# A change to a kernel

A Trainium2 kernel in raw Bass. Each change is traced through the code before it is run; then its result is given, and at the end why.

## The inputs

From the reference program:

~~~python
D_MODEL = 2048
BATCH = 1
SEQ = 256
DEPTH = 2
N_A_LAYERS = DEPTH // 2
N_B_LAYERS = DEPTH - N_A_LAYERS
HEAD_DIM = 128
ROT_DIM = HEAD_DIM // 4
ROPE_THETA = 500000.0
NORM_EPS = 1e-6
NEG_INF = -1e30
A_PATTERNS = ((128, 1), (512, 4), (2048, 16))
N_A_GROUPS = len(A_PATTERNS)
A_HEADS = 8
A_GROUP_WIDTH = A_HEADS * HEAD_DIM
A_QKV_WIDTH = N_A_GROUPS * 3 * A_GROUP_WIDTH
BAND_BLOCK = 128
B_HEADS = 8
B_QK_WIDTH = B_HEADS * 2 * HEAD_DIM
B_V_DIM = 2 * HEAD_DIM
B_V_WIDTH = B_HEADS * B_V_DIM
Q_BLOCK = 128
D_FF = 4 * D_MODEL
N_MOD = 6
kernel_name = "yoco_dilated_diffattn_adaln_trunk"
~~~

The reference program's inputs, by name, type and shape:

~~~text
x: float32 [1, 256, 2048]
c: float32 [1, 2048]
positions: int32 [1, 256]
ada_w: float32 [2, 2048, 12288]
ada_b: float32 [2, 12288]
norm_g: float32 [2, 2, 2048]
a_w_qkv: float32 [1, 2048, 9216]
a_q_gain: float32 [1, 3, 128]
a_k_gain: float32 [1, 3, 128]
a_w_o: float32 [1, 1024, 2048]
kv_ada_w: float32 [2048, 4096]
kv_ada_b: float32 [4096]
kv_norm_g: float32 [2048]
kv_w_k: float32 [2048, 2048]
kv_w_v: float32 [2048, 2048]
kv_k_gain: float32 [2, 128]
b_w_q: float32 [1, 2048, 2048]
b_q_gain: float32 [1, 2, 128]
b_lambda: float32 [1, 4, 128]
b_subln_g: float32 [1, 256]
b_w_o: float32 [1, 2048, 2048]
mlp_w1: float32 [2, 2048, 8192]
mlp_w2: float32 [2, 8192, 2048]
~~~

## The kernel

This version passes the check below. Parts that the changes do not touch are left out, as marked.

~~~python
import math
from contextlib import ExitStack
import numpy as np
import concourse.bass as bass
from concourse import mybir
P = 128
SEQ = 256
T = SEQ // P
D = 2048
KT = D // P
NC = 512
PK = 2
PIECES = KT // PK
# ... lines 14 to 20 left out
ROT = 32
HALF = ROT // 2
EPS = 1e-6
NEG = -1e30
SCALE = float(HD) ** -0.5
LAM_INIT = 0.8 - 0.6 * math.exp(-0.3)
LAYERS = 2
MAPS = 4
V_C, V_G = 0, 1
(S_SHIFT_T0, S_SCALE_T0, S_SHIFT_M0, S_SCALE_M0, S_SHIFT_T1, S_SCALE_T1, S_SHIFT_KV, S_SCALE_KV, S_SHIFT_M1,
 S_SCALE_M1) = range(10)
GATES = 4
GATE = 10
SECTIONS = (S_SHIFT_M0, S_SCALE_M0, GATE + 0, GATE + 1, S_SHIFT_T1, S_SCALE_T1, S_SHIFT_KV, S_SCALE_KV, S_SCALE_M1,
            GATE + 2, S_SHIFT_M1, GATE + 3)
GAIN_OF = {S_SCALE_T0: 0, S_SCALE_M0: 1, S_SCALE_T1: 2, S_SCALE_KV: 4, S_SCALE_M1: 3}
def dots_until(*sections):
    return (2 + max(SECTIONS.index(x) + 1 for x in sections)) * KT
ALU = mybir.AluOpType
ACT = mybir.ActivationFunctionType
F32 = mybir.dt.float32
F32R = mybir.dt.float32r
BF16 = mybir.dt.bfloat16
I32 = mybir.dt.int32
class Count:
    def __init__(self):
        self.n = 0
    def up(self, k=1):
        self.n += k
        return self.n
class Counts(dict):
    def __missing__(self, name):
        self[name] = Count()
        return self[name]
def half_banks(i, half):
    if i:
        return half % 2
    return (1, 0, 1, 0, 2, 1)[half - 2]
def cols(i, size):
    return slice(i * size, (i + 1) * size)
def after(*lists, first=0):
# ... lines 62 to 70 stand in the diff
ADA_GATE = after((1, 3, 5, 7), (0, 2, 4, 6), (0, 2, 4, 6))
# ... lines 72 to 79 stand in the diff
    with ctx:
        def sb(name, shape, dt=F32):
            return ctx.enter_context(nc.sbuf_tensor(name, shape, dt))
        sems = {}
        def sem(name):
            if name not in sems:
                sems[name] = ctx.enter_context(nc.semaphore(name))
            return sems[name]
        sb("pad", [P, 96])
        with nc.sbuf_tensor("w_lo", [P, SLOTS, PK * NC], F32R) as w_lo:
            pass
        w_raw = sb("w_raw", [P, SLOTS, PK * NC])
        w_hi = sb("w_hi", [P, SLOTS, PK * NC], F32R)
        ada_raw = sb("ada_raw", [P, ADA_SLOTS, D])
        c_row = sb("c_row", [P, D])
        gate = sb("gate", [P, 4, NC])
        xs = sb("xs", [P, T, D])
        work = sb("work", [P, 2 * D])
        hT = sb("hT", [P, 2, KT, T * P], F32R)
        st_a = sb("st_a", [P, T * NC])
        st_b = sb("st_b", [P, T * NC])
        st_x = sb("st_x", [P, T * NC])
        pT = sb("pT", [P, 2, 3 * P])
        masks = sb("masks", [P, 4, 3 * P], BF16)
        gain_rot = sb("gain_rot_sb", [P, 10, ROT])
        gain_cols = sb("gain_cols_sb", [P, 10])
        subg = sb("subg_sb", [P, 2 * HD])
        ident = sb("ident", [P, P])
        ones = sb("ones", [P, P])
        vec = sb("vec", [P, 6, KT])
        c_act = sb("c_act", [P, KT])
        modc = sb("modc", [P, 10, KT])
        biasc = sb("biasc", [P, GATE + GATES, KT])
        gate_cols = sb("gate_cols", [P, GATES, 32])
        gate_turned = sb("gate_turned", [P, GATES, 32])
        cos8 = sb("cos8", [P, T * MAPS, ROT])
        sin8 = sb("sin8", [P, T * MAPS, 2, HALF])
        small = sb("small", [P, 64])
        ssq = sb("ssq", [P, 8])
        rms = sb("rms", [P, 8])
        rstd = sb("rstd", [P, 8])
# ... lines 121 to 156 left out
        vv = sb("vv", [P, T, NC])
# ... lines 158 to 165 left out
        main = [[ctx.enter_context(nc.psum_tensor(f"main{p}{t}", [P, NC], F32)) for t in range(T)] for p in range(2)]
        tr = [ctx.enter_context(nc.psum_tensor(f"tr{b}", [P, NC], F32)) for b in range(2)]
        sc = ctx.enter_context(nc.psum_tensor("sc", [P, NC], F32))
        ov = ctx.enter_context(nc.psum_tensor("ov", [P, NC], F32))
# ... lines 170 to 207 left out
        seq_v, seq_a, seq_g = sem("seq_v"), sem("seq_a"), sem("seq_g")
# ... lines 209 to 215 left out
        def _(sp):
# ... lines 217 to 222 left out
            def ada_piece():
# ... lines 224 to 236 left out
            def chunk(ch, pieces=PIECES, ada=(), then={}):
                for j in range(pieces):
                    weight_piece()
                    if (ch, j) in ada:
                        ada_piece()
                    if j in then:
                        then[j]()
# ... lines 244 to 251 left out
            for j in range(PIECES):
# ... lines 253 to 257 left out
                if j == 0:
                    sp.dma_start(pos_i[:, :], pos_in).then_inc(small_in, 16)
                    sp.dma_start(st_a[:, 0:NC], lamb_in.partition_broadcast(P)).then_inc(small_in, 16)
# ... lines 261 to 269 left out
            for ch in range(4):
                chunk(ch, PIECES // 2, after((2, 3)) + ADA_WO, gate_steps.get(ch, {}))
# ... lines 272 to 277 left out
            for ch in range(4):
                chunk(ch, ada=ADA_Q)
            gate_steps = {2: {3: lambda: gate_write(2), 6: lambda: gate_read(2, 4 + 16)}}
            for ch in range(12):
                chunk(ch, ada=[(c - 4, j) for c, j in ADA_Q] + ADA_V, then=gate_steps.get(ch, {}))
# ... lines 283 to 291 left out
            rows = out.rearrange("(t p) d -> p t d", p=P)
            for c in range(3):
                sp.wait_ge(x_done, 4 + 16 + 4 + 12 + c + 1)
                sp.dma_start(rows[:, :, cols(c, NC)], xs[:, :, cols(c, NC)]).then_inc(stored, 16)
            for t in range(T):
                sp.wait_ge(*((x_half, 4), (x_done, 4 + 16 + 4 + 16))[t])
                sp.dma_start(rows[:, t, cols(3, NC)], xs[:, t, cols(3, NC)]).then_inc(stored, 16)
            sp.wait_ge(stored, 5 * 16)
        @block.tensor
        def _(pe):
# ... lines 302 to 308 left out
            def gemm(par, pairs, hi, lo, side=None, ready=None):
                claim_main(par)
                for j in range(pairs):
# ... lines 312 to 316 left out
                    for k in range(PK):
                        kt = PK * j + k
                        wc = slice(k * NC, (k + 1) * NC)
                        for t in range(T):
                            acc_ps, tc = main[par][t], slice(t * P, (t + 1) * P)
                            pe.matmul(acc_ps[:, :], hi[:, kt, tc], w_hi[:, s, wc], start=(kt == 0), stop=False)
                            pe.matmul(acc_ps[:, :], hi[:, kt, tc], w_lo[:, s, wc], start=False, stop=False)
                            last = pe.matmul(acc_ps[:, :], lo[:, kt, tc], w_hi[:, s, wc], start=False,
                                             stop=(kt == PK * pairs - 1))
# ... lines 326 to 328 left out
            def piece(par, pairs, hi, lo, j, s, tiles):
                for k in range(PK):
                    kt, wc = PK * j + k, cols(k, NC)
                    for t in tiles:
# ... lines 333 to 335 left out
                        last = pe.matmul(acc_ps[:, :], lo[:, kt, tc], w_hi[:, s, wc], start=False,
                                         stop=(kt == PK * pairs - 1))
# ... lines 338 to 350 left out
            def gemm_leave(par, pairs, hi, lo, side=None, units=True):
                claim_main(par)
                for j in range(pairs - HOLD):
                    piece(par, pairs, hi, lo, j, next_piece(), range(T)).then_inc(mm_done, 1)
# ... lines 355 to 357 left out
                for j in range(pairs - HOLD, pairs):
                    held.append((j, next_piece()))
                    last = piece(par, pairs, hi, lo, *held[-1], (0,))
                last.then_inc(tile_done, 1)
                for j, s in held:
                    piece(par, pairs, hi, lo, j, s, (1,)).then_inc(mm_done, 1)
                    if units and j == pairs - 2:
# ... lines 365 to 367 left out
            def gemm_arrive(par):
# ... lines 369 to 372 left out
                for j in range(HOLD):
                    held.append((j, next_piece()))
# ... lines 375 to 409 left out
            def build(pairs=PIECES, source=None, modulate=True, ahead=4, between=0):
                first, made, made_split = [n["tr0"].n, n["tr1"].n], [0], n["split"].n
                n["split"].up(pairs if modulate else 0)
# ... lines 413 to 423 left out
                def ready(j):
                    if modulate:
                        pe.wait_ge(hT_split, made_split + j + 1)
                    else:
                        late = between if j >= pairs - 2 else 0
                        pe.wait_ge(tr_free[j % 2], first[j % 2] + j // 2 + 2 + late)
                for _ in range(ahead):
                    transposes()
                return {j: [transposes] for j in range(pairs - ahead)}, ready
# ... lines 433 to 470 left out
                    for i in range(2):
                        wait_pt(i, later[i])
                        last = pv(i, HD, 2 * HD * i, (2 * pair + i) * HD)
                    last.then_inc(ov_full, 1)
                return step
            def pv_head(h, back, later=0):
                def step():
                    pe.wait_ge(ov_free, n["ov"].up())
                    values_ready(1, back)
                    wait_pt(h, later)
                    pv(h, 2 * HD, 0, h * 2 * HD).then_inc(ov_full, 1)
                return step
            def attn_a(par, back):
                pt = [[p_transposes(i, 2 * pair + i, p_done, "p") for i in range(2)] for pair in range(2)]
                return ({m: [scores(m)] for m in range(MAPS)},
                        {0: pt[0], 1: [pv_pair(0, par, back)], 2: pt[1], 3: [pv_pair(1, par, back)]})
            def attn_b(q0, back):
                pt = [p_transposes(h, 2 * h, mix_done, "mix") for h in range(2)]
                return ({m: [scores(m, q0)] for m in range(MAPS)},
                        {1: pt, 2: [pv_head(0, back)], 4: [pv_head(1, back, back)]})
            def also(side, *others):
                side = {j: list(steps) for j, steps in side.items()}
                for other in others:
                    for j, steps in other.items():
                        side[j] = side.get(j, []) + list(steps)
                return side
            def all_of(*sides):
                for side in sides:
                    for j in sorted(side):
                        for step in side[j]:
                            step()
            head_claim = {}
            def head_transposes(j, source=None):
                def step():
                    claim_tr(j % 2)
                    head_claim[j] = n[f"tr{j % 2}"].n
                    if source is None:
                        pe.wait_ge(staged, n["staged"].up())
                        last = pair_transposes(j % 2, lambda k, t: stx[:, j % 2, (t * PK + k) * P:(t * PK + k + 1) * P])
                    else:
# ... lines 511 to 518 stand in the diff
                    s = next_piece()
                    if c == 0:
                        pe.wait_ge(tr_free[j % 2], head_claim[j] + 1)
                    piece(c, pairs, hT_hi, hT_lo, j, s, range(T)).then_inc(mm_done, 1)
                    for step in side.get(i, ()):
                        step()
            qk = {3: [qk_transposes]}
            pe.sem_inc(mm_done, SLOTS)
            pe.wait_ge(consts, 2)
            pe.wait_ge(vec_in, 16)
            claim_tr(0)
            pe.transpose(tr[0][:, 0:96], cols_in[0:96, :], ident[0:96, 0:96]).then_inc(vec_full, 1)
            def spread_c():
                for q in range(4):
                    for k in range(4):
                        last = pe.matmul(c_banks[q][:, cols(k, P)], c_act[:, 4 * q + k:4 * q + k + 1].to_broadcast([P, P]),
                                         ident[:, :], start=True, stop=True)
                    last.then_inc(c_wide, 1)
            def first_transposes(j):
                claim_tr(j % 2)
                pe.wait_ge(staged, n["staged"].up())
                pair_transposes(j % 2, lambda k, t: stx[:, j % 2, (t * PK + k) * P:(t * PK + k + 1) * P]
                                ).then_inc(hT_full, 1)
            def first_piece(j, part):
                if j == 0 and part < 2:
                    claim_main(1 - part)
                if j == 0 and part == 2:
                    pe.wait_ge(x_sq, 4)
                if part == 0:
                    pe.wait_ge(modulated, j + 1)
                fills, s = divmod(n["w"].n, SLOTS)
                n["w"].up()
                pe.wait_ge(raw_in[s], 16 * (fills + 1))
                banks = (main[1], main[0], (sc, ov))[part]
                for k in range(PK):
                    for t in range(T):
                        last = pe.matmul(banks[t][:, :], stb[:, j % 2, cols(k * T + t, P)], w_raw[:, s, cols(k, NC)],
                                         start=(j == 0 and k == 0), stop=(j == PIECES - 1 and k == PK - 1))
                last.then_inc(mm_done, 1)
            pe.wait_ge(c_ready, 1)
            spread_c()
            for j in range(2):
                first_transposes(j)
            for j in range(PIECES):
                for part in range(3):
                    first_piece(j, part)
                if j + 2 < PIECES:
                    first_transposes(j + 2)
            n["split"].up(PIECES)
            h = (PIECES, hT_hi, hT_lo)
            def group(g, last):
                if g:
                    gemm(1, *h, side=also(attn_a(1, 1)[1], qk))
                    gemm(0, *h, side=qk)
                    gemm(1, *h)
                else:
                    gemm(1, *h, side={1: [qk_transposes], 5: [qk_transposes]})
                scores_, values_ = attn_a(0, 1)
                gemm(0, *h, side=also(scores_, qk))
                early = {}
                if last:
                    ahead = attn_a(1, 0)[0]
                    early = {5: ahead[0],
                             6: [*ahead[1], head_transposes(0), head_transposes(1)],
                             7: ahead[2]}
                gemm(1, *h, side=also(values_, qk, early))
                if not last:
                    gemm(0, *h, side=attn_a(1, 1)[0])
            for g in range(GROUPS):
                group(g, g == GROUPS - 1)
            scores_, values_ = attn_a(1, 1)
# ... lines 590 to 596 stand in the diff
                gemm_arrive(0)
                def hidden():
                    pe.wait_ge(read_out[0], n["ro0"].n + 1)
                    for kp in range(2):
                        claim_tr(kp)
                        pair_transposes(kp, lambda k, t: sta[:, t, (PK * kp + k) * P:(PK * kp + k + 1) * P]
                                        ).then_inc(mid_full, 1)
                def half_chunk(i, half):
                    at = half_banks(i, half)
                    if at == 2:
                        claim_tr(0)
                        claim_tr(1)
                    else:
                        claim_main(at)
                    gemm_turned((main[0], main[1], tr)[at], {2: [hidden]} if i == 0 and half == 2 else None)
                def block(i):
                    turned = [n["tr0"].n + 1, n["tr1"].n + 1]
                    made = n["mid"].n - (0 if i else 2)
                    def mid_ready(j):
                        if i == 0 and j < 2:
                            pe.wait_ge(tr_free[j], turned[j] + 1)
                        else:
                            pe.wait_ge(mid_split, made + j + 1)
                    for half in range(2, PIECES):
                        half_chunk(i, half)
                    n["mid"].up(PIECES if i else PIECES - 2)
                    gemm(0, PIECES, mid_hi, mid_lo, ready=mid_ready)
                    for c in range(1, 3):
                        gemm(c % 2, PIECES, mid_hi, mid_lo)
                    if i == 3:
                        gemm_leave(1, PIECES, mid_hi, mid_lo, units=not final)
                    else:
                        gemm(1, PIECES, mid_hi, mid_lo)
                        for half in range(2):
                            half_chunk(i + 1, half)
                for i in range(4):
                    block(i)
            mlp(False)
            gemm_arrive(0)
            for ch in range(1, 4):
                gemm(ch % 2, *h, side=qk)
            kept_split = n["split"].n
            n["split"].up(PIECES)
            gemm(0, *h, side=qk, ready=lambda j: pe.wait_ge(hT_split, kept_split + j + 1))
            gemm(1, *h, side=qk)
            def heads(kt, t):
                return head_out[:, kt // 2, t, (kt % 2) * P:(kt % 2 + 1) * P]
            for u in range(1, 4):
                scores_, values_ = attn_b((u - 1) * MAPS, 1)
                gemm(0, *h, side=scores_)
                last_unit = attn_b(3 * MAPS, 0)
                early = {5: last_unit[0][0], 6: [*last_unit[0][1], head_transposes(0, heads), head_transposes(1, heads)],
                         7: last_unit[0][2]} if u == 3 else {}
                gemm(1, *h, side=also(values_, qk, early))
            def head_done(j):
                def step():
                    pe.wait_ge(ov_free, n["ov"].n + j - 6)
                    head_transposes(j, heads)()
                return step
            scores_, values_ = last_unit
            scores_[3][0]()
# ... lines 658 to 665 stand in the diff
        @block.scalar
        def _(act):
            n = Counts()
            def split():
                n["w"].up()
                fills, s = divmod(n["w"].n - 1, SLOTS)
                act.wait_ge(raw_in[s], 16 * (fills + 1))
                act.activation(w_hi[:, s, :], w_raw[:, s, :], ACT.Copy).then_inc(hi_done, 1)
            def chunk(pieces, side=None):
                for j in range(pieces + 1):
                    for step in (side or {}).get(j, ()):
                        step()
                    if j < pieces:
                        split()
            def ended(back):
                act.wait_ge(mm_done, n["w"].n + SLOTS - back)
            def chained(ins):
                ins.then_inc(seq_a, 1)
                act.wait_ge(seq_a, n["seq"].up())
            def qk_stats(par, back=4, places=None):
                def step():
                    ended(back)
                    for t in range(T):
                        for m in range(MAPS):
                            i = t * MAPS + m
                            square = places[t][:, m * P:(m + 1) * P] if places else st_b[:, i * P:(i + 1) * P]
                            last = act.activation(square, main[par][t][:, m * P:(m + 1) * P],
                                                  ACT.Square, accum_out=ssq[:, i:i + 1])
                    chained(last)
                    act.activation(rms[:, :], ssq[:, :], ACT.Sqrt, bias=eps_t[:, :], scale=1.0 / HD).then_inc(rms_done, 1)
                return step
            def qk_scale(par):
                def step():
                    act.wait_ge(rstd_done, n["rstd"].up())
                    act.wait_ge(qk_full, n["qk"].n)
                    for t in range(T):
                        for m in range(MAPS):
                            i = t * MAPS + m
                            last = act.activation(sta[:, t, m * P:(m + 1) * P], main[par][t][:, m * P:(m + 1) * P],
                                                  ACT.Copy, scale=rstd[:, i:i + 1])
                    last.then_inc(scaled, 1)
# ... lines 707 to 709 left out
            def move_tile0(dst, first, kinds=1):
                def step():
# ... lines 712 to 714 left out
                    for c in range(kinds):
                        last = act.activation(dst[:, c::kinds, 0:P], source[:, c::kinds, :], ACT.Copy,
                                              scale=gain_cols[:, first + c:first + c + 1])
# ... lines 718 to 754 left out
            def squares(c):
                if n["sq"].n:
                    act.wait_ge(x_sq, n["sq"].n)
                for t, bank in enumerate((sc, ov)):
                    last = act.activation(bank[:, :], xs[:, t, cols(c, NC)], ACT.Square, accum_out=ssx[:, t, c:c + 1])
# ... lines 760 to 775 left out
            def high(j, sections, first=False, back=4):
                bank = tr[j % 2]
                def step():
                    if j == 0 and not first:
# ... lines 780 to 783 left out
                    if sections:
                        if first:
# ... lines 786 to 790 left out
                        for k in range(PK):
                            g_col, s_col = (modc[:, x, PK * j + k:PK * j + k + 1] for x in sections)
                            part = slice(k * T * P, (k + 1) * T * P)
# ... lines 794 to 829 left out
            def tile_root(t):
                def step():
# ... lines 832 to 834 left out
                    act.activation((sc, ov)[t][:, :], xs[:, t, cols(3, NC)], ACT.Square,
# ... lines 836 to 867 left out
            def tables():
# ... lines 869 to 871 left out
                for t in range(T):
                    ang = small[:, t * HALF:(t + 1) * HALF].unsqueeze(1)
                    mag = small[:, (T + t) * HALF:(T + t + 1) * HALF].unsqueeze(1)
                    maps = slice(t * MAPS, (t + 1) * MAPS)
# ... lines 876 to 884 left out
            for q in range(2):
                act.wait_ge(c_wide, q + 1)
                act.activation(c_row[:, cols(q, NC)], c_banks[q][:, :], ACT.Copy).then_inc(c_spread, 1)
# ... lines 888 to 980 left out
            side[4].append(qk_stats(1, places=(sc, ov)))
            side[5].append(qk_scale(1))
            side[8].append(move_tile0(qT[:, 3 * MAPS:4 * MAPS, :], 8, 2))
# ... lines 984 to 996 left out
        def _(dve):
# ... lines 998 to 1012 left out
            def ada_piece():
# ... lines 1014 to 1027 left out
            def chunk(ch, pieces, side=None, ada=()):
                for j in range(pieces + 1):
                    for step in (side or {}).get(j, ()):
                        step()
                    if j < pieces:
                        split()
                        if (ch, j) in ada:
                            ada_piece()
# ... lines 1036 to 1040 left out
            def rope(first, kinds=1):
                def step():
# ... lines 1043 to 1046 left out
                    gain = gain_rot[:, first:first + kinds, :].unsqueeze(1)
# ... lines 1048 to 1054 left out
            def move_tile1(dst, first, kinds=1):
                def step():
                    dve.wait_ge(qk_full, n["qk"].up(2))
                    source = tr[1][:, :].rearrange("p (m n) -> p m n", m=MAPS)
                    for c in range(kinds):
                        last = dve.tensor_scalar(dst[:, c::kinds, P:2 * P], source[:, c::kinds, :],
                                                 gain_cols[:, first + c:first + c + 1], None, ALU.mult)
                    last.then_inc(tr_free[1], 1)
                return step
            def mask_scores(m, mask):
                def step():
                    dve.wait_ge(sc_full, n["sc"].up())
                    dve.memset(scratch[:, :], 0.0)
                    for t, c in ((0, slice(0, P)), (1, slice(P, 3 * P))):
# ... lines 1069 to 1093 left out
            def merged():
                settled()
                dve.sem_inc(den_inv, 1)
            def merge(quad, pair, den_too=True):
                def step():
                    dve.wait_ge(ov_full, n["ov"].up())
                    if pair == 1 and den_too:
                        chained(dve.tensor_tensor(den[:, quad, :], den[:, quad, :], corr8[:, :], ALU.mult))
                        dve.tensor_tensor(den[:, quad, :], den[:, quad, :], d8[:, :], ALU.add)
                    for i in range(2):
                        for t in range(T):
                            m = 2 * pair + i
                            o = group_out[:, quad * MAPS + m, t, :]
                            last = dve.scalar_tensor_tensor(
                                out=o, in0=o, scalar=corr8[:, 2 * m + t:2 * m + t + 1],
                                in1=ov[:, (i * T + t) * HD:(i * T + t + 1) * HD], op0=ALU.mult, op1=ALU.add)
                    last.then_inc(ov_free, 1)
                return step
            def mix(h):
                def step():
# ... lines 1114 to 1116 left out
                    tiles = [(t, slice(0, P) if t == 0 else slice(P, 3 * P)) for t in range(T)]
# ... lines 1118 to 1183 left out
            def stage_unit(u):
                t, quad = divmod(u, 2)
                def step():
                    dve.wait_ge(hT_full, n["hT"].n + u - 1)
                    dve.tensor_scalar(stx[:, u % 2, :], xs[:, t, cols(quad, NC)], rstdx[:, t:t + 1], None,
# ... lines 1189 to 1202 left out
            def leave(t, back=0):
                def step():
# ... lines 1205 to 1213 left out
                    xc = xs[:, t, cols(3, NC)]
                    dve.tensor_tensor(xc, xc, sta[:, t, :], ALU.add).then_inc((x_half, x_done)[t], 1)
                return step
            def arrive(keep=False, soon=False):
# ... lines 1218 to 1221 left out
                early = [sum_part, leave(0), tile_recip(0), stage_unit(0)]
                if soon:
                    early = [leave(0), sum_part, tile_recip(0), stage_unit(0)]
                side = {0: early if soon else [],
                        2: [*([] if soon else early), units[0], leave(1, 2), *kept[0]],
# ... lines 1227 to 1236 left out
            def update(c, back=4, fresh=False):
                def step():
                    ended(back)
                    if fresh:
                        dve.wait_ge(gate_in, n["gate"].up(16))
                    settled()
                    for t in range(T):
                        last = dve.tensor_tensor(stb[:, t, :], main[c % 2][t][:, :], gate[:, c, :], ALU.mult)
                    last.then_inc(read_out[c % 2], 1)
                    settled()
                    for t in range(T):
                        xc = xs[:, t, cols(c, NC)]
                        last = dve.tensor_tensor(xc, xc, stb[:, t, :], ALU.add)
                    last.then_inc(x_done, 1)
                return step
# ... lines 1252 to 1258 left out
            freq = np.float32(500000.0) ** (-np.arange(0, ROT, 2, dtype=np.float32) / np.float32(ROT))
# ... lines 1260 to 1280 left out
            for q in range(2, 4):
                dve.wait_ge(c_wide, q + 1)
                dve.tensor_copy(c_row[:, cols(q, NC)], c_banks[q][:, :]).then_inc(c_spread, 1)
# ... lines 1284 to 1286 left out
            def angles():
                dve.wait_ge(small_in, 16 * 2)
                lm = st_a[:, 0:NC].rearrange("p (a b) -> p a b", a=4)
# ... lines 1290 to 1321 left out
                if j == 2:
                    dve.wait_ge(lam_exp, 1)
                    chained(dve.tensor_tensor(lam[:, 4:5], lam[:, 3:4], lam[:, 2:3], ALU.subtract))
                    chained(dve.tensor_scalar(lam[:, 5:6], lam[:, 4:5], -LAM_INIT, None, ALU.add))
            pair(PIECES - 1)()
            dve.sem_inc(lo_done, 3 * PIECES)
            n["w"].up(3 * PIECES)
            n["hT"].up(PIECES + PIECES // 2)
            q4, k4 = qT[:, 0:MAPS, :], kT[:, :, :]
            def invert_den(quad):
                def step():
                    settled()
                    dve.reciprocal(rden[:, quad * 8:(quad + 1) * 8], den[:, quad, :]).then_inc(den_inv, 1)
                return step
            def group(g, last):
                sc4 = [mask_scores(m, masks[:, g, :]) for m in range(MAPS)]
                def qkv_chunk(c, side):
                    chunk((g, c), PIECES, side, ADA_QKV)
                if g:
                    qkv_chunk(0, {4: [move_pt, invert_rms], 5: [rope(g), merge(1, 0)], 6: [move_pt],
                                  7: [merge(1, 1)], 8: [move_tile1(q4, g)]})
                    qkv_chunk(1, {4: [invert_rms], 5: [rope(GROUPS + g)], 8: [move_tile1(k4, GROUPS + g)]})
                    qkv_chunk(2, {})
                else:
                    qkv_chunk(2, {3: [invert_rms], 4: [rope(g)], 5: [move_tile1(q4, g), invert_rms],
                                  6: [rope(GROUPS + g)], 8: [move_tile1(k4, GROUPS + g)]})
                qkv_chunk(3, {4: [invert_rms, sc4[0]], 5: [rope(g), sc4[1]], 6: [sc4[2]], 7: [sc4[3]],
                              8: [move_tile1(q4, g), running_max(0)]})
                qkv_chunk(4, {4: [move_pt, invert_rms], 5: [rope(GROUPS + g), merge(0, 0)], 6: [move_pt],
                              7: [merge(0, 1)], 8: [move_tile1(k4, GROUPS + g), *([invert_den(0)] if last else [])]})
                if not last:
                    qkv_chunk(5, {4: [sc4[0]], 5: [sc4[1]], 6: [sc4[2]], 7: [sc4[3]], 8: [running_max(1)]})
            dve.wait_ge(consts, 3)
            dve.wait_ge(gain_in, 16 * 3)
            for g in range(GROUPS - 1):
                group(g, False)
            group(GROUPS - 1, True)
            sc4 = [mask_scores(m, masks[:, GROUPS - 1, :]) for m in range(MAPS)]
            lows = [low_of_heads(j) for j in range(PIECES)]
            def all_exps():
                dve.wait_ge(p_done, 2 * MAPS * GROUPS)
# ... lines 1363 to 1370 stand in the diff
                def mid_rows():
                    for kp in range(2):
                        dve.wait_ge(mid_full, n["mid"].up())
                        dve.wait_ge(hi_part, n["hi"].up())
                        dve.tensor_tensor(mid_lo[:, cols(kp, PK), :], tr[kp][:, :].rearrange("p (k n) -> p k n", k=PK),
                                          mid_hi[:, cols(kp, PK), :].bitcast(F32), ALU.subtract).then_inc(tr_free[kp], 1)
                def sum_turned(i, half):
                    def step():
                        at = half_banks(i, half)
                        banks = (main[0], main[1], tr)[at]
                        dve.wait_ge(copied, n["copied"].up())
                        for f in range(2):
                            part = sta[:, half % 2, cols(f, T * P)]
                            last = dve.tensor_tensor(part, banks[f][:, T * P:2 * T * P], part, ALU.add)
                        last.then_inc(summed, 1)
                        dve.wait_ge(summed, n["summed"].up())
                        if at == 2:
                            for done in tr_free:
                                dve.sem_inc(done, 1)
                        else:
                            dve.sem_inc(read_out[at], 1)
                    return step
                def mid_turned(half):
                    def step():
                        dve.wait_ge(hi_part, n["hi"].up())
                        dve.tensor_tensor(mid_lo[:, cols(half, PK), :],
                                          sta[:, half % 2, :].rearrange("p (k n) -> p k n", k=PK),
                                          mid_hi[:, cols(half, PK), :].bitcast(F32), ALU.subtract).then_inc(mid_split, 1)
                    return step
                def block(i, last=False):
                    first = i == 0
                    sides = [{2: [mid_turned(2 * c - 2)], 4: [sum_turned(i, 2 * c - 1)], 6: [mid_turned(2 * c - 1)],
                              8: [sum_turned(i, 2 * c)]} for c in range(1, 4)]
                    if first:
                        sides[0] = {7: [mid_rows], 8: [sum_turned(i, 2)]}
                    sides += [{2: [mid_turned(6)], 4: [sum_turned(i, 7)], 6: [mid_turned(7)]}]
                    sides += [{4: [update(c, fresh=first and c == 0)]} for c in range(3)]
                    for c in range(7):
                        chunk(c if first else 8 * (i - 1) + c, PIECES, sides[c], first_ada if first else ada)
                    if not last:
                        chunk(7 if first else 8 * (i - 1) + 7, PIECES, {4: [update(3)], 8: [sum_turned(i + 1, 0)]},
                              first_ada if first else ada)
# ... lines 1413 to 1415 left out
            for ch in range(4):
                chunk(ch, PIECES, {4: [invert_rms], 5: [rope(8, 2)],
                                   8: [move_tile1(qT[:, (ch - 1) * MAPS:ch * MAPS, :], 8, 2)]} if ch else
                      arrive(True), ADA_Q)
            causal = [mask_scores(m, masks[:, 3, :]) for m in range(MAPS)]
            kv_ada = [(c - 4, j) for c, j in ADA_Q] + ADA_V
# ... lines 1422 to 1425 left out
            side[4].append(invert_rms)
            side[5].append(rope(8, 2))
            side[8].append(move_tile1(qT[:, 3 * MAPS:4 * MAPS, :], 8, 2))
# ... lines 1429 to 1437 left out
            section_chunk(8, {1: [causal[0]], 2: [causal[1], negate_max(0)], 3: [causal[2], *lows[0:2]],
                              4: [causal[3], negate_max(1)], 5: [*lows[2:4], mix(0)], 6: [*lows[4:6], mix(1)],
                              8: [move_pt]})
            section_chunk(9, {1: [sub_norm(6)], 2: [sub_norm(7)], 4: [lows[6]], 5: [lows[7]]})
            section_chunk(10, {2: [update(0, fresh=True)], 4: [update(1)]})
            section_chunk(11, {4: [update(2)]})
# ... lines 1444 to 1447 left out
        def _(pool):
# ... lines 1449 to 1452 left out
            def stage(pairs, source):
                for j in pairs:
# ... lines 1455 to 1483 left out
                                              compare_op=ALU.is_ge, fill=NEG, base=0, pattern=[[-1, P]],
                                              channel_multiplier=1)
            last = pool.affine_select(out=masks[:, 0, P:2 * P], in_=masks[:, 0, P:2 * P], compare_op=ALU.is_ge,
                                      fill=NEG, base=0, pattern=[[1, P]], channel_multiplier=-1)
            last.then_inc(consts, 1)
            pool.wait_ge(x_rstd, 1)
            stage(range(PIECES), x_rows)
            pool.wait_ge(den_inv, 1)
            stage(range(2), head_rows)
            n["hT"].up(2)
            def arrive(updates):
                for t in range(T):
                    n["hT"].up(2)
                    pool.wait_ge(x_rstd, updates + t)
                    pool.wait_ge(hT_full, n["hT"].n - 2)
                    pool.tensor_scalar(stx[:, 1, :], xs[:, t, cols(1, NC)], rstdx[:, t:t + 1], 1.0, ALU.mult,
                                       ALU.mult).then_inc(staged, 1)
                stage(range(HOLD, PIECES), x_rows)
            arrive(2)
            arrive(4)
            n["hT"].up(PIECES)
            arrive(6)
def kernel(**inputs):
    from concourse import bacc
    from concourse.bass_utils import run_bass_kernel_spmd
    f = {k: np.asarray(v) for k, v in inputs.items()}
    def section(name, s):
        w, b = (f["kv_ada_w"], f["kv_ada_b"]) if name == "kv" else (f["ada_w"][name], f["ada_b"][name])
        return w[:, cols(s, D)], b[cols(s, D)]
    order = [section(*a) for a in ((0, 0), (0, 1), (0, 3), (0, 4), (0, 2), (0, 5), (1, 0), (1, 1), ("kv", 0), ("kv", 1),
                                   (1, 2), (1, 4), (1, 3), (1, 5))]
    ada = [w for w, _ in order]
    ada[10:12] = [ada[11], ada[10]]
    by_column = [w.T.reshape(KT, P, D) for w in ada]
    first = np.stack([w.reshape(PIECES, PK, P, D) for w in by_column[0:2]], axis=1)
    bias = [b for _, b in order]
    bias_cols = np.stack([b.reshape(KT, P) for b in (*bias[0:4], *bias[6:10], bias[12], bias[11], bias[4], bias[5],
                                                     bias[10], bias[13])])
    def pieces(w):
        k, m = w.shape
        return w.reshape(k // (PK * P), PK, P, m // NC, NC).transpose(3, 0, 2, 1, 4).reshape(-1, PK * NC)
# ... lines 1525 to 1534 stand in the diff
        for quad in range(2):
# ... lines 1536 to 1542 stand in the diff
            for u in range(4):
                stream += [pieces(f["kv_w_k"][:, cols(u, NC)]), pieces(f["kv_w_v"][:, cols(u, NC)])]
            stream.append(first_two(pieces(f["b_w_o"][0]), 6))
        for b in range(4):
            w1 = f["mlp_w1"][layer][:, cols(b, D)]
            stream += [turned_pieces(w1) if b else np.concatenate([pieces(w1[:, 0:NC]), turned_pieces(w1[:, NC:])]),
                       pieces(f["mlp_w2"][layer][cols(b, D)])]
    vecs = np.concatenate([f["c"].reshape(-1, P), f["norm_g"].reshape(-1, P), f["kv_norm_g"].reshape(-1, P)])
    gains = np.concatenate([f["a_q_gain"][0], f["a_k_gain"][0], f["kv_k_gain"], f["b_q_gain"][0]], axis=0)
    arrays = {
        "x": f["x"].reshape(SEQ, D),
        "vecs": vecs,
        "pos": f["positions"].reshape(T, P).T,
        "gain_rot": gains[:, :ROT].reshape(-1),
        "gain_cols": gains[:, ROT:].T,
        "subg": f["b_subln_g"].reshape(-1),
        "lamb": f["b_lambda"].reshape(-1),
        "ada": np.concatenate([w.reshape(-1, D) for w in (first, *by_column[2:])]),
        "bias_cols": bias_cols.transpose(2, 0, 1),
        "w": np.concatenate(stream),
    }
    nc = bacc.Bacc("TRN2", target_bir_lowering=False, num_devices=1)
    args = []
    arrays = {k: np.ascontiguousarray(a) for k, a in arrays.items()}
    for name, a in arrays.items():
        args.append(nc.dram_tensor(name, a.shape, mybir.dt.from_np(a.dtype), kind="ExternalInput").ap())
    args.append(nc.dram_tensor("out", (SEQ, D), F32, kind="ExternalOutput").ap())
    gate_rows = nc.dram_tensor("gate_rows", (GATES, D), F32, kind="Internal").ap()
    trunk(nc, gate_rows, *args)
    r = run_bass_kernel_spmd(nc, [arrays], core_ids=[0])
    return r.results[0]["out"].reshape(1, SEQ, D)
~~~

## The check

Each version is built for the chip and then run in the instruction-level simulator with its race detector on. The run must end, and the outputs must be finite and agree with the reference within bounds. A version can fail by a data race, a semaphore race, a deadlock, NaN or inf, wrong values, a read of memory that it has not written, or a refusal by the build. The simulator fills memory that was never written with NaN and refuses most reads of bytes that still belong to an earlier tile.

## Change 1, to the kernel above

~~~diff
--- before.py
+++ after.py
@@ -62,9 +62,9 @@
     return [(c, j) for c, js in enumerate(lists, first) for j in js]
 FIRST_PIECES = 4
 ADA_QKV = [((g, c), j) for g, c, js in (
-    (0, 2, (4, 7)), (0, 3, (0, 5, 7)), (0, 4, (0, 2, 5, 7)), (0, 5, (0, 1, 2, 7)), (1, 0, (0, 5, 7)),
-    (1, 1, (0, 5, 7)), (1, 2, (0, 2, 4, 6)), (1, 3, (0, 5, 7)), (1, 4, (0, 5, 7)), (1, 5, (0, 2, 7)),
-    (2, 0, (0, 5, 7)), (2, 1, (0, 5, 7)), (2, 2, (0, 2, 4, 6)), (2, 3, (0, 5, 7)), (2, 4, (0, 5, 7))) for j in js]
+    (0, 2, (4, 7)), (0, 3, (0, 5, 7)), (0, 4, (0, 1, 6)), (0, 5, (0, 1, 2, 7)), (1, 0, (0, 6, 7)),
+    (1, 1, (0, 2, 5, 7)), (1, 2, (0, 2, 4, 6)), (1, 3, (0, 5, 7)), (1, 4, (0, 2, 6)), (1, 5, (0, 2, 7)),
+    (2, 0, (0, 6, 7)), (2, 1, (0, 5, 7)), (2, 2, (0, 2, 4, 6)), (2, 3, (0, 5, 7)), (2, 4, (0, 2, 6))) for j in js]
 DRAIN = 2
 HOLD = 4
 ADA_WO = after((0, 2), first=3)
@@ -72,8 +72,8 @@
 ADA_FIRST = after((3, 5, 7), (0, 2, 5), (0, 2, 5, 7), (0, 2, 5), (0, 2, 4), first=3)
 ADA_MLP = after(*[(0, 3, 5)] * 5, (0,), *[(0, 3, 5)] * 5, (0,), *[(0, 3, 5)] * 5, (0,),
                 (0, 3, 5), (0, 3, 5), (0, 2, 5, 7), (0, 2, 5), (0, 2, 4))
-ADA_Q = after((), (0, 5, 7), (0, 5, 7), (0, 5, 7), (0, 3, 6), (0, 5, 7), (0,))
-ADA_V = after((7,), (5, 7), (0, 6), (5, 7), (0, 6), (5, 7), (0, 6), (5, 7), (2, 5, 7), (0, 2), first=2)
+ADA_Q = after((), (0, 5, 7), (0, 5, 7), (0, 5, 7), (0, 6, 7), (0, 5, 7), (0,))
+ADA_V = after((7,), (5, 7), (0, 6), (5, 7), (0, 6), (1, 2), (), (5, 6, 7), (2, 5, 7), (0, 2, 5), first=2)
 ADA_GATE_B = after((1, 3, 5, 7), (0, 2, 4, 6), (0, 2, 4, 6))
 def trunk(nc, gate_rows, x_in, vecs_in, pos_in, gain_rot_in, gain_cols_in, subg_in, lamb_in, ada_in, bias_cols_in, w_in, out):
     ctx = ExitStack()
@@ -511,8 +511,10 @@
                         last = pair_transposes(j % 2, lambda k, t: source(PK * j + k, t))
                     last.then_inc(hT_full, 1)
                 return step
-            def first_two(pairs, early, side):
-                order = [(c, j) for js in (range(early), range(early, pairs)) for c in range(2) for j in js]
+            def first_two(pairs, early, side, by_pair=False):
+                order = [(c, j) for c in range(2) for j in range(early)]
+                order += [(c, j) for j in range(early, pairs) for c in range(2)] if by_pair else [
+                    (c, j) for c in range(2) for j in range(early, pairs)]
                 for i, (c, j) in enumerate(order):
                     if j == 0:
                         claim_main(c)
@@ -590,7 +592,7 @@
             scores_[3][0]()
             first_two(PIECES // 2, 2, {1: values_[0], 2: values_[1] + values_[2],
                                        3: [head_transposes(2), pv_pair(1, 1, 1, (1, 0))],
-                                       4: [head_transposes(3)]})
+                                       4: [head_transposes(3)]}, by_pair=True)
             gemm(0, PIECES // 2, hT_hi, hT_lo)
             gemm_leave(1, PIECES // 2, hT_hi, hT_lo)
             def mlp(final):
@@ -658,8 +660,8 @@
             pe.wait_ge(ov_free, n["ov"].n + 1)
             first_two(PIECES, 6, {0: [head_transposes(2, heads), head_transposes(3, heads)],
                                   1: [head_transposes(4, heads), head_transposes(5, heads)],
-                                  4: values_[1], 5: [pv_head(0, 0)], 6: [pv_head(1, 1)],
-                                  8: [head_done(6)], 9: [head_done(7)]})
+                                  4: values_[1], 6: [pv_head(0, 1)], 7: [pv_head(1, 1)],
+                                  9: [head_done(6)], 10: [head_done(7)]})
             gemm(0, *h)
             gemm_leave(1, *h)
             mlp(True)
@@ -1363,8 +1365,8 @@
             chunk(0, PIECES // 2, {1: [sc4[0]], 2: [sc4[1]], 3: [sc4[2], *lows[0:2]],
                                    4: [sc4[3], running_max(1), all_exps, den_update, move_pt]})
             chunk(1, PIECES // 2, {1: [merge(1, 0, False), merged, move_pt],
-                                   2: [merge(1, 1, False), merged, lows[2]], 4: [lows[3]]})
-            chunk(2, PIECES // 2, {1: [ada_piece], 2: [update(0, fresh=True)], 3: [ada_piece], 4: [update(1)]})
+                                   2: [lows[2], merge(1, 1, False), merged], 4: [lows[3]]})
+            chunk(2, PIECES // 2, {2: [update(0, 3, fresh=True)], 3: [ada_piece], 4: [update(1), ada_piece]})
             chunk(3, PIECES // 2, {4: [update(2)]}, ADA_WO)
             def mlp(ada, first_ada):
                 chunk(0, PIECES, arrive(soon=bool(ada)))
@@ -1525,10 +1527,11 @@
     def turned_pieces(w):
         k, m = w.shape
         return w.reshape(k // (QK * P), QK, P, m // (T * P), T * P).transpose(3, 0, 2, 1, 4).reshape(-1, PK * NC)
-    def first_two(rows, early):
+    def first_two(rows, early, by_pair=False):
         w = rows.reshape(4, -1, P, PK * NC)
-        two = [w[c, js] for js in (slice(0, early), slice(early, None)) for c in range(2)]
-        return np.concatenate([*two, *w[2:4]]).reshape(-1, PK * NC)
+        late = w[0:2, early:]
+        late = late.transpose(1, 0, 2, 3) if by_pair else late
+        return np.concatenate([*w[0:2, 0:early], *late, *w[2:4]]).reshape(-1, PK * NC)
     qkv = f["a_w_qkv"][0].reshape(D, GROUPS, 3, 2, NC)
     stream = []
     for g in range(GROUPS):
@@ -1536,7 +1539,7 @@
             for part in range(3):
                 stream.append(pieces(qkv[:, g, part, quad]))
     stream[0:3] = [np.stack([w.reshape(PIECES, P, PK * NC) for w in stream[0:3]], axis=1).reshape(-1, PK * NC)]
-    stream.append(first_two(pieces(f["a_w_o"][0]), 2))
+    stream.append(first_two(pieces(f["a_w_o"][0]), 2, True))
     for layer in range(LAYERS):
         if layer:
             stream.append(pieces(f["b_w_q"][0]))
~~~

### Trace

1. Hunks, in order.
 - `ADA_QKV`: moves ada pieces between (chunk, j) places. It touches the `ada_raw` ring, filled by `ada_piece` on SP and read by `ada_piece` on DVE.
 - `ADA_Q` and `ADA_V`: the same kind of move in layer B.
 - PE `first_two`: gains `by_pair`, reordering the late pieces over `main[0]`, `main[1]`, `mm_done` and the weight slots.
 - PE first call: `by_pair=True`.
 - PE second call: `pv_head(0, 0)` at 5 becomes `pv_head(0, 1)` at 6; `pv_head(1, 1)` moves 6 to 7; `head_done` moves 8, 9 to 9, 10. Touches `ov`, `tr`, `ov_free`.
 - DVE chunk 1: `lows[2]` goes before `merge(1, 1, False), merged`. Chunk 2: `update(0, 3, fresh=True)`, ada pieces from steps 1, 3 to 3, 4.
 - Host `first_two` and its first call: weight stream order.

2. Ada counts, `ADA_QKV`. Old rows: 2+3+4+4+3, 3+4+3+3+3, 3+3+4+3+3 = 48. New rows: 2+3+3+4+3 = 15, 4+4+3+3+3 = 17, 3+3+4+3+3 = 16, total 48. `ADA_Q` old and new: 3+3+3+3+3+1 = 16. `ADA_V` old: 1+2+2+2+2+2+2+2+3+2 = 20; new: 1+2+2+2+2+2+0+3+3+3 = 20. Totals hold, so every weight row is still consumed.

3. Do sections still finish before use? A section is `KT` = 16 pieces. The 48 QKV pieces end SHIFT_M0, SCALE_M0 and GATE 0, now at (2,4) j=6, before the output projection. The `ADA_Q` pieces end GATE 2 at chunk 6-4=2, j=0, unchanged; SP's `gate_write(2)` is at chunk 2, j=3, after it. The `ADA_V` pieces feed SHIFT_M1 and the start of GATE 3, whose printed use lies in or after the last MLP. Closed.

4. Can the SP and DVE ada orders block each other? In the printed `chunk` functions both call `ada_piece` after weight j when `(ch, j)` is in the list, so the orders agree. In the w_o phase SP issues at (0,2), (0,3), (3,0), (3,2); DVE consumes two at chunk 2, steps 3 and 4, then `ADA_WO`. Two before, two now.
 Could SP stall at (3,0) on a full ring while DVE sits in `update(0, 3, fresh=True)` at step 2 waiting for `gate_in`? That needs SP's gate read to lie after (3,0). The lines that fill `gate_steps` for this phase, and `ADA_SLOTS`, are left out. Gate 0 is finished before the phase starts and its first use is in chunk 2; no printed line puts the read later. This remains a small unknown.

5. Weight order. Host: `w` is [4 chunks, 4 pairs, P, 1024]. `*w[0:2, 0:2]` gives (0,0),(0,1),(1,0),(1,1). `late` is w[0:2, 2:], transposed to [j, c, P, 1024], giving (0,2),(1,2),(0,3),(1,3). Then `*w[2:4]` gives two arrays of four. All concatenated arrays are 3-D with the same tail, total 16. PE: `for j in range(early, pairs) for c in range(2)` gives the same order. For layer B, `by_pair` is false on both sides; `late` unpacks by c, the old order with early=6. Closed.

6. PE waits in the new order. i=4 is (0,2): `head_claim[2]` was set at step 3, and it waits `tr_free[0]` from `lows[2]`. i=5 is (1,2), same pair, no wait needed as PE matmuls issue after it. i=6 is (0,3): `head_claim[3]` was set at step 4. i=7 is (1,3). Both `claim_main` calls still happen at j==0. Start and stop follow kt per bank, and the two chunks have separate banks `main[c][t]`, so interleaving does not clear the other's has_written bits (the Trainium skill's PSUM page makes clearing per bank × quadrant). Closed.

7. Is `update(0, 3)` late enough? Let S be pieces before w_o. Chunks 0 and 1 are 8 pieces. At chunk 2 step 2 the DVE count is S+10. The printed ACT `ended` waits `n["w"].n + SLOTS - back`; the DVE version is left out but takes the same parameter. With back 3 that is S+7 pieces done, beyond the initial `SLOTS` increment. The last (0,·) piece is i=6, the seventh. Exact. With the old back 4 it would have been six, one too few under the new order. `update(1)` at step 4: S+12-4 = S+8, covering i=7. `update(2)` at chunk 3 step 4: S+16-4 = S+12, unchanged. TensorE matmuls complete in program order by the Trainium skill's TensorE page, so the count names the pieces.

8. `lows[2]` before `merge(1, 1)`: is there a cycle? PE step 3 runs `head_transposes(2)` first, then `pv_pair(1, 1, 1, (1, 0))`. The transposes need `staged` for pair 2, which follows the first `merged` (DVE chunk 1 step 1, whose `ov_full` comes from PE step 2). So `lows[2]` can run on the transpose without `pv_pair(1)`. Then `merge(1, 1)` takes `ov_full` and `merged` raises `den_inv`, allowing pair 3, whose transposes are at PE step 4 after i=4. i=4 needs `lows[2]`, now earlier, and weight 4, split before chunk 1 step 1. `lows[3]` at step 4 has all 8 weights split. No cycle on printed lines.
 If ACT staged pair 3 before taking the high part of pair 2, a cycle would arise; those ACT lines are left out. PE already transposes pair 2 before producing `ov` for pair 3's heads, so the opposite order is the natural one there.

9. `lows[2]` writing hT_lo: earlier readers are matmuls issued before `head_transposes(2)` on PE, and `hT_full` from it follows their completion. Closed.

10. Layer B `pv_head`. Order with early=6: i0..5 are (0,0..5), i6 is (1,0), where `claim_main(1)` runs. At old step 5 `main[1]` had not been claimed again, hence back 0; at step 6 it has, hence back 1, as `pv_head(1, 1)` at old step 6 shows. `later` stays 0: between `values_[1]` at 4 and step 7 there is no `head_transposes`, so `tr` has no further claim. Closed.

11. Layer B progress. DVE chunk 9 step 1 has split weights 0..8; `sub_norm(6)` needs `pv_head(0)` after i6: fine. `sub_norm(7)` at step 2 needs PE past i7, split. `lows[6]` at step 4 (splits 0..11) needs PE past i9; `lows[7]` at step 5 (0..12) needs PE past i10. DVE's `move_pt` at chunk 8 step 8 serves the `wait_pt` at i7 with splits 0..7 made. `head_done` evaluates `n["ov"].n + j - 6` at run time after both pv steps, still so at 9 and 10.
 ACT's high parts for pairs 6 and 7 are left out; they must sit at chunk 9 step 2 and 3 or later. DVE's use at 4 and 5 fits that.

12. Lost spacing on DVE: where ada pieces left (such as (0,4) j=5), `split()` still stands between the steps, and `update` keeps its own `settled()`. At chunk 2 step 4 the ada piece follows `update(1)`, whose inputs it shares none of in printed lines. No new hazard seen.

13. Weighing: the counts, the weight order, the back value 3 and the back value 1 all agree with the new order. The riskiest new access is `update(0, 3)` reading `main[0]`; the S+7 count in step 7 closes it. What remains is a hang through unseen ACT or SP placement. The forecast is a pass.

Verdict before the run: it passes the check (chance of passing: 84 in 100).

### Result

The version passed the check. It also gave the right result on a Trainium2 chip.

## Why change 1 passed

A near version failed with a data race:

~~~text
PsumBankConflict: PSUM bank conflict (core 0): DVE READ(main00) and the earlier PE WRITE(main00) both use PSUM bank 0, partitions 0-31, and nothing orders them: the earlier instruction is PE instruction #1970 and engine DVE is only synchronized with PE instructions through #1961.
Prior Instruction I-4497 :  PE Matmult out=[dt.float32@main00_set:[[512, 128], [1, 512]]] in=[dt.float32r@w_hi_set+512:[[6144, 128], [1, 512]], dt.float32r@hT_set+5888:[[8192, 128], [1, 128]]] start_tensor_calc=False stop_tensor_calc=True tile_size=(128, 128) tile_position=(0, 0) 
[cut]
~~~

From that version to this one (the hunks that bear on the fault; 3 others are left out):

~~~diff
--- before.py
+++ after.py
@@ -512,6 +512,8 @@
                     last.then_inc(hT_full, 1)
                 return step
-            def first_two(pairs, early, side):
-                order = [(c, j) for c in range(2) for j in range(early)] + [(c, j) for j in range(early, pairs) for c in range(2)]
+            def first_two(pairs, early, side, by_pair=False):
+                order = [(c, j) for c in range(2) for j in range(early)]
+                order += [(c, j) for j in range(early, pairs) for c in range(2)] if by_pair else [
+                    (c, j) for c in range(2) for j in range(early, pairs)]
                 for i, (c, j) in enumerate(order):
                     if j == 0:
@@ -591,5 +593,5 @@
             first_two(PIECES // 2, 2, {1: values_[0], 2: values_[1] + values_[2],
                                        3: [head_transposes(2), pv_pair(1, 1, 1, (1, 0))],
-                                       4: [head_transposes(3)]})
+                                       4: [head_transposes(3)]}, by_pair=True)
             gemm(0, PIECES // 2, hT_hi, hT_lo)
             gemm_leave(1, PIECES // 2, hT_hi, hT_lo)
@@ -1365,5 +1367,5 @@
             chunk(1, PIECES // 2, {1: [merge(1, 0, False), merged, move_pt],
                                    2: [lows[2], merge(1, 1, False), merged], 4: [lows[3]]})
-            chunk(2, PIECES // 2, {1: [ada_piece], 2: [update(0, fresh=True)], 3: [ada_piece], 4: [update(1)]})
+            chunk(2, PIECES // 2, {2: [update(0, 3, fresh=True)], 3: [ada_piece], 4: [update(1), ada_piece]})
             chunk(3, PIECES // 2, {4: [update(2)]}, ADA_WO)
             def mlp(ada, first_ada):
~~~

The riskiest spot is DVE reading `main[0]` while the first output-projection chunk is still accumulating. With `by_pair=True` PE runs (0,0), (0,1), (1,0), (1,1), (0,2), (1,2), (0,3), (1,3), so chunk 0 ends with the seventh piece. At chunk 2 step 2, ten pieces of this phase have been split. `update(0, 3, fresh=True)` waits for ten minus three, which is seven, and so covers (0,3). `update(1)` at step 4 waits for eight.

The near version used the same order with the default `back=4`, so it waited for only six pieces, ending at (1,2). The blamed matmul reads `hT_set+5888`, which is the low half at kt 7, token tile 0, with stop set. That is pair 3 writing `main00`. It is the ninth of that piece's twelve matmuls, and #1970 is nine past #1961, which fits DVE being ordered only through the end of (1,2). The reader is likely the multiply in `update`; the message does not print it.

The rule, from the message, is that a PSUM bank needs an order between its PE writer and DVE reader. The Trainium skill's PSUM page says such a collision on the chip raises an error and gives wrong data. The near version on a chip was not run.

The trace in hindsight. The forecast was right. Step 7 decided it: it counted S+10 at step 2, took off 3, reached S+7, and said that a back of 4 under the new order would be one too few, which is the near version's fault. 

Steps 3, 4, 8, 10, 11 and 12 rested partly on left-out lines: the ada layout and section uses, the SP gate steps and `ADA_SLOTS`, the ACT staging order and `values_ready`. The pass settles for the simulator the doubts of steps 4, 8 and 11 about a hang, and it also ran right on a chip. Step 7's `ended` for DVE is left out as well, but the message's gap of nine instructions fits the ACT form.

To carry over. When the order of matmul pieces over two accumulators is interleaved, recount for each reader how many pieces its semaphore wait covers and check that the last piece of its own bank is among them.
